# A change to a kernel

A Trainium2 kernel in Tile. Each change is traced through the code before it is run; then its result is given, and at the end why.

## The inputs

From the reference program:

~~~python
D_MODEL = 1024
BATCH = 1
SEQ = 1024
DEPTH = 2
BLOCK_Q = 128
EPS = 1e-6
NEG_INF = -1e30
ROPE_THETA = 10000.0
MLA_HEADS = 8
MLA_Q_RANK = 256
MLA_KV_RANK = 128
MLA_NOPE = 64
MLA_ROPE = 32
MLA_QK = MLA_NOPE + MLA_ROPE
MLA_V = 64
SB_HEADS = 8
SB_DIM = 64
SB_WIDTH = SB_HEADS * SB_DIM
FOX_HEADS = 16
FOX_DIM = 64
FOX_WIDTH = FOX_HEADS * FOX_DIM
D_FF = ((8 * D_MODEL // 3 + 255) // 256) * 256
EVEN_IN = MLA_Q_RANK + MLA_KV_RANK + MLA_ROPE + 3 * SB_WIDTH
EVEN_OUT = MLA_HEADS * MLA_V + SB_WIDTH
ODD_IN = 3 * FOX_WIDTH + FOX_HEADS
ODD_OUT = FOX_WIDTH
kernel_name = 'hybrid_mla_stickbreaking_fox_block'
_drawn_inputs = setup_inputs
def setup_inputs(seed: int = 0) -> dict:
    key = jax.random.key(seed)
    ks = iter(jax.random.split(key, 32))
    def dense(shape):
        return jax.random.normal(next(ks), shape, jnp.float32) * shape[0] ** -0.5
    def gain(n):
        return 1.0 + 0.1 * jax.random.normal(next(ks), (n,), jnp.float32)
    x = jax.random.normal(next(ks), (BATCH, SEQ, D_MODEL), jnp.float32)
    offsets = jax.random.randint(next(ks), (BATCH, 1), 0, SEQ, dtype=jnp.int32)
    positions = (offsets + jnp.arange(SEQ, dtype=jnp.int32)[None, :]).astype(jnp.int32)
    return {
        'x': x,
        'positions': positions,
        'l0_attn_norm': gain(D_MODEL),
        'l0_w_in': dense((D_MODEL, EVEN_IN)),
        'l0_mla_q_a_norm': gain(MLA_Q_RANK),
        'l0_mla_w_q_up': dense((MLA_Q_RANK, MLA_HEADS * MLA_QK)),
        'l0_mla_kv_a_norm': gain(MLA_KV_RANK),
        'l0_mla_w_kv_up': dense((MLA_KV_RANK, MLA_HEADS * (MLA_NOPE + MLA_V))),
        'l0_mla_q_norm': gain(MLA_QK),
        'l0_mla_k_norm': gain(MLA_QK),
        'l0_w_o': dense((EVEN_OUT, D_MODEL)),
        'l0_ffn_norm': gain(D_MODEL),
        'l0_w_gate': dense((D_MODEL, D_FF)),
        'l0_w_up': dense((D_MODEL, D_FF)),
        'l0_w_down': dense((D_FF, D_MODEL)),
        'l1_attn_norm': gain(D_MODEL),
        'l1_w_in': dense((D_MODEL, ODD_IN)),
        'l1_fox_f_bias': 3.0 + 0.5 * jax.random.normal(next(ks), (FOX_HEADS,), jnp.float32),
        'l1_fox_q_norm': gain(FOX_DIM),
        'l1_fox_k_norm': gain(FOX_DIM),
        'l1_w_o': dense((ODD_OUT, D_MODEL)),
        'l1_ffn_norm': gain(D_MODEL),
        'l1_w_gate': dense((D_MODEL, D_FF)),
        'l1_w_up': dense((D_MODEL, D_FF)),
        'l1_w_down': dense((D_FF, D_MODEL)),
    }
def setup_inputs(seed=0):
    import zlib
    import numpy as np
    out = dict(_drawn_inputs(seed))
    spreads = {}
    factors = {'l0_mla_q_a_norm': 5.447,
     'l0_mla_kv_a_norm': 3.097,
     'l0_mla_q_norm': 4.685,
     'l0_mla_k_norm': 4.721,
     'l1_attn_norm': 2.751,
     'l1_fox_q_norm': 5.196,
     'l1_fox_k_norm': 5.103}
    for name, (base, spread) in spreads.items():
        noise = np.random.default_rng([zlib.crc32(name.encode()), seed]).standard_normal(out[name].shape)
        drawn = base * np.exp(spread * noise) if base else spread * noise
        out[name] = __import__('jax').numpy.asarray(drawn.astype(out[name].dtype))
    for name, factor in factors.items():
        out[name] = (out[name] * factor).astype(out[name].dtype)
    return out
~~~

## The kernel

This version passes the check below. Parts that the changes do not touch are left out, as marked.

~~~python
import math
from contextlib import ExitStack
import numpy as np
import concourse.bass as bass
import concourse.tile as tile
from concourse import mybir
F32 = mybir.dt.float32
F32R = mybir.dt.float32r
BF16 = mybir.dt.bfloat16
I32 = mybir.dt.int32
AF = mybir.ActivationFunctionType
ALU = mybir.AluOpType
AX = mybir.AxisListType
PSUM = bass.MemoryType.PSUM
DRAM = bass.MemoryType.DRAM
P = 128
T = 1024
H = 512
EPS = 1e-6
NEG = -1e30
NB = T // P
VW = 65
DOWN = (3, 3, 3, 2)
ORDER = (1, 6, 5, 7, 2, 4, 3)
MU = (62, 2, 2)
BUFS = {"b4": 28, "TA": 3, "TB": 3, "C": 6, "hA": 2, "hB": 2, "r1": 1, "U2": 1, "U3": 1, "rs0": 1, "rs1": 1, "raw": 6, "S": 3, "wo": 5,
        "M": 2, "m8": 2, "mr": 2, "rd": 2, "rr": 2}
BANKS = {"pa": 2, "pb": 2, "pc": 2, "pd": 2}
AR = {"Sm": ("pa", "pb", "pc"), "sm": ("pa", "pb", "pc"), "St": ("pa", "pb", "pc")}
LAG = 12
RLAG = 7
MOFF = 56
PRE = 2
AMD = {(6, 0), (7, 0)}
FGT = 7
LATE = (0,)
PESQ = (0, 16)
EB4 = 3
SQT = "C"
VPRE = 6
GA = {0: (0, 2), 8: (0, 2), 16: (0, 1, 2, 3), 24: (0, 2)}
ROT = {"f": 2, "m": 2}
HK0 = (63, 70, 80)
HK1 = (127, 134, 144)
RINGS = {"T": ("TA", "TB"), "mt": ("S", "TB"), "hl": ("hA", "hB"), "hm": ("hA",), "s": ("hB", "b4"), "m": ("hA", "b4", "hB", "b4"), "f": ("hA", "b4", "hB", "b4"),
         "Ex": ("TA", "TB", "b4"), "Ey": ("TA", "TB", "raw"), "Ez": ("TA", "raw", "TB", "S"), "Eb": ("TA", "b4", "TB", "b4"),
         "ba": ("pa",), "bb": ("pb",), "bc": ("pc",), "pm": ("pd",), "mu": ("pc",), "Ss": ("pa", "pb"),
         **AR}
MAGIC = 12582912.0
PI_A, PI_B, PI_C = 6.28125, 1.9350051879882812e-3, 3.0199159819567529e-7
CST = {}
# ... lines 52 to 56 left out
CSTW = _off
CSTP = CST["ceil"][1]
class Steps:
    def __init__(self, gen, n, each):
        self.gen, self.due, self.each = gen, {}, each
        self.steps = range(0, n)
    def run(self, t):
        if t == self.steps[-1]:
            for _ in self.gen:
                pass
        elif t % self.each == 0:
            next(self.gen, None)
class Heads:
    def __init__(self, k, ph, n, lag, first, second, load, vsrc, oS, hooks={}, keep=False):
        self.hooks, self.keep = hooks, keep
        self.k, self.ph, self.n, self.lag, self.first, self.second, self.load = k, ph, n, lag, first, second, load
        self.vsrc, self.oS = vsrc, oS
        self.st, self.fix, self.due, self.ob = {}, {}, {}, {}
        self.steps = range(-3, n * NB + lag + 8 + 2 * RLAG)
    def later(self, k, f, *args):
        self.due.setdefault(self.step + k, []).append((f, args))
    def run(self, t):
        self.step = t
        k, n, st = self.k, self.n, self.st
        h, b = divmod(t + 3, NB)
        if h < n and b == 0:
            st[h] = {"h": h, "s": self}
            self.load(self, st[h], 0)
        if h < n and b == 6:
            self.load(self, st[h], 1)
        g, c = divmod(t - self.lag + VPRE, NB)
        if 0 <= g < n and c == 0 and g % 2 == 0:
            self.v = k.loadv(self.vsrc, g // 2)
        g, c = divmod(t - self.lag, NB)
        if 0 <= g < n and c == 0:
            if g % 2 == 0:
                self.o = [k.tl(x, "o") for x in (("rs0", "rs1") if g // 2 % 2 else ("U2", "U3"))]
            st[g].update(v=self.v, vi=g % 2, o=self.o, oS=self.oS[g // 2])
            st.pop(g - 2, None)
        h, b = divmod(t, NB)
        if 0 <= h < n:
            self.first(st[h], (b + ROT.get(self.ph, 0)) % NB, b)
        if 0 <= g < n:
            self.second(st[g], c)
        for f, args in self.due.pop(t, ()):
            f(*args)
        if t in self.hooks:
            self.hooks[t]()
def drive(*streams):
    at = min(s.steps[0] + o for s, o in streams)
    end = max(s.steps[-1] + o for s, o in streams)
    for t in range(at, end + 1):
        for s, o in streams:
            if t - o in s.steps:
                s.run(t - o)
    assert not any(s.due for s, _ in streams)
class Trunk:
    def __init__(self, tc, I, out):
        self.tc, self.nc, self.I, self.out = tc, tc.nc, I, out
        self.turn = {}
        self.rings = dict(RINGS)
    def tl(self, tag, name, shape=(P, H), dt=F32):
        if tag in self.rings:
            tag = self.ring(tag)
        return self.big.tile(list(shape), dt, name=name, tag=tag, bufs=BUFS[tag])
    def ring(self, name):
        tags = self.rings[name]
        self.turn[name] = n = self.turn.get(name, -1) + 1
        self.last = tags[n % len(tags)]
        return self.last
    def hl(self, name, shape=(P, 2, H), dt=F32R, ring="hl"):
        return self.tl(ring, name, shape, dt)
    def bank(self, name, shape=(P, H), ring="St"):
        return self.ps.tile(list(shape), F32, name=name, tag=self.ring(ring), bufs=BANKS[self.last])
    def split(self, hi, lo, src, sign=1.0):
        nc = self.nc
        if sign == 1.0:
            nc.scalar.activation(hi, src, AF.Copy)
            nc.vector.tensor_tensor(lo, src, hi.bitcast(F32), ALU.subtract)
        else:
            nc.scalar.activation(hi, src, AF.Copy, scale=sign)
            nc.vector.scalar_tensor_tensor(lo, src, sign, hi.bitcast(F32), ALU.mult, ALU.subtract)
    def add(self, o, a, b, pool=False):
        (self.nc.gpsimd if pool else self.nc.vector).tensor_tensor(o, a, b, ALU.add)
    def gadd(self, o, a, b, op):
        return self.nc.gpsimd.tensor_tensor(o, a, b, op)
    def load(self, dst, src):
        return self.nc.sync.dma_start(dst, src)
    def constants(self, es):
        tc, nc, I = self.tc, self.nc, self.I
        cp = self.cp
        c = cp.tile([P, CSTP], F32, name="cst")
        self.load(c, I["cst"][:, 0:CSTP])
        m = self.hl("cstm", (P, CSTW - CSTP), F32)
        self.load(m, I["cst"][:, CSTP:CSTW])
        self.c = lambda n: c[:, CST[n][0]:CST[n][1]]
        def cm(n):
            return m[:, CST[n][0] - CSTP:CST[n][1] - CSTP]
        self.ident = self.c("ident")
        self.identb = cp.tile([P, P], BF16, name="identb")
        nc.vector.tensor_copy(self.identb, self.ident)
        self.ceil = self.c("ceil")
        self.zi = cp.tile([P, H], F32, name="zi")
        nc.vector.memset(self.zi, 0.0)
        nc.vector.tensor_copy(self.zi[:, H - P:H], self.ident)
        self.maskk = cp.tile([P, 2 * P], BF16, name="maskkb")
        nc.vector.tensor_copy(self.maskk, cm("maskk"))
        self.maskq = cp.tile([P, P], BF16, name="maskqb")
        nc.vector.tensor_scalar(self.maskq, self.ceil, 0.0, None, ALU.min)
        self.blk = cp.tile([P, 2, 32], F32R, name="blkr")
        nc.vector.tensor_copy(self.blk, cm("blk").rearrange("p (a b) -> p a b", a=2))
        self.rblk = cp.tile([P, 32], F32R, name="rblkr")
        nc.vector.tensor_copy(self.rblk, cm("rblk"))
        self.kblk = cp.tile([P, 32], F32R, name="kblkr")
        nc.vector.tensor_copy(self.kblk, cm("kblk"))
        self.oner = cp.tile([P, P], F32R, name="oner")
        nc.vector.tensor_scalar(self.oner, self.ident, 0.0, 1.0, ALU.mult, ALU.add)
        self.one = self.oner.bitcast(F32)
        self.eps = cp.tile([P, 1], F32, name="eps")
        nc.vector.memset(self.eps, EPS)
        g = cp.tile([P, I["gains"].shape[1]], F32, name="gains")
        self.load(g, I["gains"])
        self.g = g
        self.gq = cp.tile([P, 3], F32, name="gq")
        nc.vector.tensor_scalar(self.gq[:, 0:2], g[:, 35:37], 96 ** -0.5, None, ALU.mult)
        nc.vector.tensor_scalar(self.gq[:, 2:3], g[:, 39:40], 0.125, None, ALU.mult)
        self.gn = cp.tile([P, 2], F32, name="gn")
        nc.vector.tensor_scalar(self.gn[:, 0:1], self.gq[:, 2:3], -1.0, None, ALU.mult)
        nc.vector.tensor_scalar(self.gn[:, 1:2], g[:, 40:41], -1.0, None, ALU.mult)
        self.half = cp.tile([P, P], F32R, name="halfr")
        nc.vector.tensor_copy(self.half, cm("half"))
        self.dr = es.enter_context(tc.tile_pool(name="dram", bufs=1, space=DRAM))
    def rstd(self, out, ps, n, tag="T"):
        nc = self.nc
        rows = ps.shape[0]
        y = self.tl(tag, "y", ps.shape)
        out = y if out is None else out
        t = self.tl(tag, "t", ps.shape)
        nc.scalar.activation(y, ps, AF.Abs_reciprocal_sqrt, bias=self.eps[0:rows], scale=1.0 / n)
        nc.vector.scalar_tensor_tensor(t, y, -0.5 / n, y, ALU.mult, ALU.mult)
        nc.vector.scalar_tensor_tensor(t, ps, n * EPS, t, ALU.add, ALU.mult)
        nc.vector.scalar_tensor_tensor(out, t, 1.5, y, ALU.add, ALU.mult)
        return out
    def xadds(self, xa, xb):
        X11, X12, X21, X22 = xa[0], xa[1], xb[0], xb[1]
        T1 = self.tl("T", "T1")
        self.gadd(T1, X12, X11, ALU.subtract)
        T2 = self.tl("T", "T2")
        self.gadd(T2, X22, T1, ALU.subtract)
        T3 = X12
        self.gadd(T3, X22, X12, ALU.subtract)
        T4 = self.tl("T", "T4")
        self.gadd(T4, T2, X21, ALU.subtract)
        return (1, X11), (6, T2), (5, T1), (7, T3), (2, X21), (4, T4), (3, X22)
    def xprep(self, X, i, xa, xb):
        self.xsplit(X, i, self.xadds(xa, xb))
    def xsplit(self, X, i, parts):
        for n, s in parts:
            t = self.tl("b4", "xo", (P, 2, H), F32R)
            X[n, i] = t
            self.split(t[:, 0], t[:, 1], s)
    def pair(self, w, nk, X, evac, first=None, acc=None):
        nc = self.nc
        raw = []
        for b in range(4):
            t = self.tl("raw", "raw", (P, 4, P))[:, 0:nk]
            self.load(t, w[:, b])
            raw.append(t)
        A11, A12, A21, A22 = raw
        def s(name):
            return self.tl("S", name, (P, 4, P))[:, 0:nk]
        S1 = s("S1")
        self.gadd(S1, A21, A22, ALU.add)
        S2 = s("S2")
        self.gadd(S2, S1, A11, ALU.subtract)
        S3 = s("S3")
        self.gadd(S3, A11, A21, ALU.subtract)
        S4 = s("S4")
        self.gadd(S4, A12, S2, ALU.subtract)
        A = {}
        src = {1: A11, 6: S2, 5: S1, 7: S3, 2: A12, 4: A22, 3: S4}
        for n in ORDER:
            t = self.tl("hl" if first and n in ORDER[5:] else "wo", "wo", (P, 2, 4, P), F32R)
            self.split(t[:, 0, 0:nk], t[:, 1, 0:nk], src[n], -1.0 if n == 4 else 1.0)
            A[n] = t
        if first or acc is None:
            r1 = self.tl("r1", "r1")
            U2 = self.tl("U2", "U2")
            U3 = self.tl("U3", "U3")
        if first:
            return self.kmajor(A, X, first, evac, r1, U2, U3)
        ba, bb, bc = [self.bank(n, ring=n) for n in ("ba", "bb", "bc")]
        def prod(n, bank, first):
            m = 0
            for k in range(nk):
                for a, b in ((0, 0), (0, 1), (1, 0)):
                    nc.tensor.matmul(bank, A[n][:, a, k], X[n, k][:, b], start=first and m == 0,
                                     stop=m == 3 * nk - 1, skip_group_check=True)
                    m += 1
        if acc is not None:
            r = {}
            def plus(ti, hf, bank):
                if (ti, hf) not in r:
                    r[ti, hf] = acc(ti, hf)
                nc.vector.tensor_tensor(r[ti, hf], bank, r[ti, hf], ALU.add)
            prod(1, ba, True)
# ... lines 263 to 268 left out
            plus(1, 1, bc)
            prod(7, bb, False)
            plus(1, 1, bb)
            evac(1, 1, r[1, 1])
            prod(2, ba, False)
            plus(0, 0, ba)
            evac(0, 0, r[0, 0])
            prod(4, bb, False)
            plus(1, 0, bb)
            evac(1, 0, r[1, 0])
            prod(3, bc, False)
            plus(0, 1, bc)
            evac(0, 1, r[0, 1])
            return
        prod(1, ba, True)
        nc.scalar.copy(r1, ba)
        prod(6, bb, True)
        nc.vector.tensor_tensor(U2, bb, r1, ALU.add)
        prod(5, bc, True)
        prod(7, bb, False)
        nc.vector.tensor_tensor(U3, bb, r1, ALU.add)
        prod(2, ba, False)
        evac(0, 0, ba, None)
        evac(1, 1, bc, U3)
        prod(4, bb, False)
        evac(1, 0, bb, r1)
        prod(3, bc, False)
        evac(0, 1, bc, U2)
    def kmajor(self, A, X, ks, evac, r1, U2, U3):
        nc = self.nc
        bank = {n: self.bank(f"P{n}", ring=r) for n, r in
                ((1, "ba"), (6, "bb"), (5, "bc"), (7, "bb"), (2, "ba"), (4, "pm"), (3, "bc"))}
        for m, k in enumerate(ks):
            for n in ORDER:
                for i, (a, b) in enumerate(((0, 0), (0, 1), (1, 0))):
                    nc.tensor.matmul(bank[n], A[n][:, a, k], X[n, k][:, b], start=m == 0 and i == 0,
                                     stop=m == len(ks) - 1 and i == 2, skip_group_check=True)
        nc.scalar.copy(r1, bank[1])
        nc.vector.tensor_tensor(U2, bank[6], r1, ALU.add)
        nc.vector.tensor_tensor(U3, bank[7], U2, ALU.add)
        evac(0, 0, bank[2], r1)
        evac(1, 1, bank[5], U3)
        nc.vector.tensor_tensor(U2, bank[5], U2, ALU.add)
        evac(1, 0, bank[4], U3)
        evac(0, 1, bank[3], U2)
    def emul(self, out, bank, add, m):
        nc = self.nc
        if add is None:
            nc.vector.tensor_tensor(out, bank, m, ALU.mult)
        else:
            nc.vector.tensor_tensor(out, bank, add, ALU.add)
            self.gadd(out, out, m, ALU.mult)
    def spill_hl(self, dst, hf, c, lo_pool=False, swap=False, ring="hl", gain=None):
        nc = self.nc
        t = self.hl("sp", ring=ring)
        hi, lo = (t[:, 1], t[:, 0]) if swap else (t[:, 0], t[:, 1])
        nc.scalar.activation(hi, c, AF.Copy, scale=1.0 if gain is None else gain)
        if gain is not None:
            nc.vector.scalar_tensor_tensor(lo, c, gain, hi.bitcast(F32), ALU.mult, ALU.subtract)
        elif lo_pool:
            self.gadd(lo, c, hi.bitcast(F32), ALU.subtract)
        else:
            nc.vector.tensor_tensor(lo, c, hi.bitcast(F32), ALU.subtract)
        nc.sync.dma_start(dst.rearrange("l p t -> p l t")[:, :, hf * H:(hf + 1) * H], t.bitcast(F32))
    def entry(self, gcol):
        return {"X": {}, "g": gcol, "rs": [self.tl(f"rs{h}", f"rs{h}", dt=F32R if gcol == 16 else F32) for h in range(2)], "n": 0}
    def absorb(self, e, i, x, out=None):
        if e["g"] not in LATE:
            self.squares(e, x, out)
        nc = self.nc
        q = []
        for a, k in enumerate((i, i + 4)):
            row = []
            pr = self.hl("xg2", dt=F32) if out == "hl" else None
            for h in range(2):
                c = x[a][h]
                y = pr[:, h] if out == "hl" else self.tl("C", "xg")
                gain = self.g[:, e["g"] + k:e["g"] + k + 1]
                if 2 * a + h in GA[e["g"]]:
                    nc.scalar.activation(y, c, AF.Copy, scale=gain)
                else:
                    nc.vector.tensor_scalar(y, c, gain, None, ALU.mult)
                row.append(y)
            q.append(row)
        self.xprep(e["X"], i, q[0], q[1])
        if e["g"] in LATE:
            self.squares(e, x, out)
        if i == 3:
            self.norms(e)
    def squares(self, e, x, out):
        nc = self.nc
        for a in range(2):
            for h in range(2):
                first = e["n"] < 2
                pe = e["g"] in PESQ
                sq = e["rs"][h] if first and not pe else self.tl(SQT if out is True else "T", "sq")
                nc.scalar.activation(sq, x[a][h], AF.Square)
                if pe:
                    if e["n"] == 0:
                        e["pm"] = self.bank("pmr", ring="pm")
                    nc.tensor.matmul(e["pm"][64 * h:64 * h + 64], self.one[:, 0:64], sq, start=first, stop=e["n"] > 13,
                                     skip_group_check=True)
                elif not first:
                    self.add(e["rs"][h], e["rs"][h], sq)
                e["n"] += 1
    def eps_rows(self, e):
        nc = self.nc
        for h in range(2):
            v = self.tl("T", "ev", (64, H))
            nc.vector.tensor_scalar(v, e["pm"][64 * h:64 * h + 64], EPS / 1024, EPS * EPS, ALU.mult, ALU.add)
            t = e["rs"][h]
            nc.scalar.copy(t[0:64], v)
            nc.vector.tensor_tensor(t[64:P], v, t[0:64].bitcast(F32), ALU.subtract)
    def from_eps(self, em):
        nc = self.nc
        out = []
        for h in range(2):
            pm = self.bank("pme", ring="pm")
            nc.tensor.matmul(pm, self.oner, em[h], start=True, stop=True)
            n = 64 * EPS
            y = self.tl("T", "ye")
            t = self.tl("T", "te")
            nc.scalar.activation(y, pm, AF.Abs_reciprocal_sqrt, scale=1.0 / n)
            nc.vector.scalar_tensor_tensor(t, y, -0.5 / n, y, ALU.mult, ALU.mult)
            nc.vector.tensor_tensor(t, pm, t, ALU.mult)
            r = self.tl(f"rs{h}", f"rs{h}")
            nc.vector.scalar_tensor_tensor(r, t, 1.5, y, ALU.add, ALU.mult)
            out.append(r)
        return out
    def norms(self, e):
        if e["g"] == 16:
            return self.eps_rows(e)
        if e["g"] in PESQ:
            r = self.rstd(None, e["pm"], 1024)
            for h in range(2):
                for b in range(2):
                    self.nc.scalar.copy(e["rs"][h][64 * b:64 * b + 64], r[64 * h:64 * h + 64])
            return
        for h in range(2):
            t = self.hl("ahl")
            self.split(t[:, 0], t[:, 1], e["rs"][h])
            pm = self.bank("pmr", ring="pm")
            self.ssq_mm(pm, self.oner, t, True, True)
            self.rstd(e["rs"][h], pm, 1024)
    def enter(self, src, gcol):
        e = self.entry(gcol)
        for i in range(4):
            q = []
            for k in (i, i + 4):
                x = self.tl("b4" if i < EB4 else "hl", "x", (P, 2, H))
                for h in range(2):
                    self.load(x[:, h], src[k * P:(k + 1) * P, h * H:(h + 1) * H])
                q.append([x[:, 0], x[:, 1]])
            self.absorb(e, i, q, True)
        return e["X"], e["rs"]
    def sq_hl(self, c):
        nc = self.nc
        sq = self.tl("T", "sqh")
        nc.scalar.activation(sq, c, AF.Square)
        t = self.hl("sqhl")
        nc.vector.tensor_copy(t[:, 0], sq)
        self.gadd(t[:, 1], sq, t[:, 0].bitcast(F32), ALU.subtract)
        return t
    def ssq_mm(self, ps, lhsT, t, start, stop):
        nc = self.nc
        nc.tensor.matmul(ps, lhsT, t[:, 0], start=start, stop=False, skip_group_check=True)
        nc.tensor.matmul(ps, lhsT, t[:, 1], start=False, stop=stop, skip_group_check=True)
    def ssq_full(self, ps, lhsT, c, start, stop, tag="T"):
        sq = self.tl(tag, "sqf")
        self.nc.scalar.activation(sq, c, AF.Square)
        self.nc.tensor.matmul(ps, lhsT.bitcast(F32), sq, start=start, stop=stop, skip_group_check=True)
    def vtile(self, ring):
        t = self.hl("vhl", (P, 4, 2, 2, VW), ring=ring)
        for l in range(2):
            self.nc.gpsimd.memset(t[:, :, :, l, 64:VW].bitcast(F32), 1.0 - l)
        return t
    def v_rows(self, dst, hf, c):
        nc = self.nc
        pm = self.bank("pmv", (P, 4, 2, 64), ring="pm")
        for b in range(4):
            nc.tensor.transpose(pm[:, b].rearrange("p a d -> p (a d)"), c[:, b * P:(b + 1) * P], self.ident)
        t = self.vtile("hl")
        nc.scalar.activation(t[:, :, :, 0, 0:64], pm, AF.Copy)
        nc.vector.tensor_tensor(t[:, :, :, 1, 0:64], pm, t[:, :, :, 0, 0:64].bitcast(F32), ALU.subtract)
        nc.sync.dma_start(dst[:, hf * 4:hf * 4 + 4], t.bitcast(F32))
    def rope_tables(self):
        nc, I, d = self.nc, self.I, self.dr
        pos = d.tile([16, T], I32, name="posr")
# ... lines 457 to 463 left out
        for name, quarter in (("cos", 1), ("sin", 0)):
            k = self.tl("T", f"k{name}", (P, P))
            nc.vector.tensor_scalar(k, ang, 0.5 / math.pi, 0.25 * quarter, ALU.mult, ALU.add)
            nc.vector.tensor_scalar(k, k, MAGIC, None, ALU.add)
            nc.vector.tensor_scalar(k, k, MAGIC, None, ALU.subtract)
            r = self.tl("T", f"r{name}", (P, 2, P))
            r0 = r[:, 0]
# ... lines 471 to 478 left out
            sc = d.tile([2, 16, T], F32, name=f"{name}d")
# ... lines 480 to 482 left out
    def rope_load(self):
        out = []
        for sc, name in zip(self.tabs, ("cos", "sin")):
            t = self.tl("b4", name, (P, T))
            for i in range(4):
                self.load(t[32 * i:32 * i + 32], sc)
            out.append(t)
        self.cos, self.sin = out
    def rotate(self, out, src, hf):
        nc = self.nc
        sl = slice(hf * H, (hf + 1) * H)
        sw = self.tl("mt", "sw")
        nc.vector.stream_shuffle(sw, src, list(range(16, 32)) + list(range(16)))
        self.gadd(sw, sw, self.sin[:, sl], ALU.mult)
        self.gadd(out, src, self.cos[:, sl], ALU.mult)
        self.gadd(out, out, sw, ALU.add)
    def layer0_in(self):
        nc, I, tc = self.nc, self.I, self.tc
        d = self.dr
        self.mq = d.tile([6, 2, P, T], F32, name="mq")
        self.mk = d.tile([6, 2, P, T], F32, name="mk")
        self.sq = d.tile([4, 2, P, T], F32, name="sq")
        self.sk = d.tile([4, 2, P, T], F32, name="sk")
        self.vS = d.tile([8, P, NB, 2, 2, VW], F32, name="vS")
        X, rs = self.enter(I["xT"], 0)
        w = I["w0in"]
        craw = d.tile([2, P, T], F32, name="craw")
        kraw = d.tile([2, P, T], F32, name="kraw")
        def ev_raw(dst):
            def f(ti, hf, bank, add):
                c = self.tl("C", "c")
                self.emul(c, bank, add, rs[hf])
                nc.sync.dma_start(dst[ti, :, hf * H:(hf + 1) * H], c)
            return f
        def ev_hl(dst, j):
            def f(ti, hf, bank, add):
                c = self.tl("C", "c")
                self.emul(c, bank, add, rs[hf])
                self.spill_hl(dst[j + ti], hf, c)
            return f
        def ev_v(j):
            def f(ti, hf, bank, add):
                c = self.tl("C", "c")
                self.emul(c, bank, add, rs[hf])
                self.v_rows(self.vS[j + ti], hf, c)
            return f
        self.pair(w[0], 4, X, ev_raw(craw), first=(0, 1, 2, 3))
        self.rope_tables()
        self.pair(w[1], 4, X, ev_raw(kraw))
        for j in (0, 2):
            self.pair(w[2 + j // 2], 4, X, ev_hl(self.sq, j))
            if j == 0:
                self.latents(craw, kraw)
        for j in (0, 2):
            self.pair(w[4 + j // 2], 4, X, ev_hl(self.sk, j))
        for j in (0, 2):
            self.pair(w[6 + j // 2], 4, X, ev_v(4 + j))
        self.craw, self.kraw = craw, kraw
    def latents(self, craw, kraw):
        nc = self.nc
        self.nS = self.dr.tile([3, 2, P, 2, H], F32, name="nS")
        for i, n, src, gcol in ((0, 2, craw, 32), (2, 1, kraw, 34)):
            for h in range(2):
                ps = self.bank("psn", ring="pm")
                cs = []
                for k in range(n):
                    c = self.tl("C", "cs")
                    self.load(c, src[k, :, h * H:(h + 1) * H])
                    self.ssq_full(ps, self.one, c, k == 0, k == n - 1)
                    cs.append(c)
                r = self.rstd(None, ps, n * P)
                for k in range(n):
                    nc.vector.scalar_tensor_tensor(cs[k], cs[k], self.g[:, gcol + k:gcol + k + 1], r, ALU.mult, ALU.mult)
# ... lines 556 to 559 left out
        nc, I = self.nc, self.I
# ... lines 561 to 578 left out
        def normed(i, n, h):
            row = []
            for k in range(n):
                t = self.tl("b4", "n", (P, 2, H), F32R)
                self.load(t.bitcast(F32), self.nS[i + k, h])
                row.append(t)
            return row
        def up(wh, rhs):
            ps = self.bank("psu", ring="mu")
            n, m = 3 * len(rhs), 0
            for k, r in enumerate(rhs):
                for a, b in ((0, 0), (0, 1), (1, 0)):
                    nc.tensor.matmul(ps, wh(a, k), r[:, b], start=m == 0, stop=m == n - 1)
                    m += 1
            return ps
        def spread(rr, j):
            pb = self.bank("pb", ring="mu")
            nc.tensor.matmul(pb, sel[:, j], rr, start=True, stop=True)
            return pb
# ... lines 598 to 617 left out
        def place(h, which, g, us, rr):
            dst = self.mq if which == 0 else self.mk
            gq = self.gq if which == 0 else self.g[:, 37:39]
            u = us[0]
            nc.vector.tensor_scalar(u, u, gq[:, 1:2], None, ALU.mult)
            self.rotate(u, u, h)
            for n in (1, 2):
                nc.vector.scalar_tensor_tensor(us[n], us[n], gq[:, 0:1], spread(rr, n), ALU.mult, ALU.mult)
                self.spill_hl(dst[2 * g + n - 1], h, us[n], lo_pool=True, ring="hm")
            nc.vector.tensor_tensor(u, u, spread(rr, 0), ALU.mult)
            self.spill_hl(dst[4 + g], h, u, lo_pool=True, ring="hm")
# ... lines 629 to 666 left out
    def layer1_in(self, e):
        nc, I, tc = self.nc, self.I, self.tc
        d = self.dr
        self.fq = d.tile([8, 2, P, T], F32, name="fq")
        self.fk = d.tile([8, 2, P, T], F32, name="fk")
        self.vF = d.tile([8, P, NB, 2, 2, VW], F32, name="vF")
        X, em = e["X"], e["rs"]
# ... lines 674 to 699 left out
        def ev_v(j):
            def f(ti, hf, bank, add):
                c = self.tl("C", "c")
                self.emul(c, bank, add, rs[hf])
                self.v_rows(self.vF[j + ti], hf, c)
            return f
# ... lines 706 to 716 left out
    def forget(self, X, rs):
        nc, I, d = self.nc, self.I, self.dr
        self.crow = d.tile([2, 16, T], F32, name="crow")
        def ft(name, shape, dt=F32):
            return self.tl("T", name, shape, dt)
        wf = self.tl("T", "wf", (P, 8, 16))
# ... lines 723 to 725 left out
        self.split(wh[:, :, 0:16], wh[:, :, 32:48], wf)
        def mm(ps, n, base, start, stop):
            for k in range(4):
                for b in range(2):
                    nc.tensor.matmul(ps, wh[:, base + k], X[n, k][:, b], start=start and k == 0 and b == 0,
                                     stop=stop and k == 3 and b == 1, skip_group_check=True)
# ... lines 732 to 740 left out
        fz = d.tile([16, T], F32, name="fz")
        flog = d.tile([16, T], F32, name="flog")
# ... lines 743 to 754 left out
        nc.scalar.activation(e, e, AF.Exp, scale=-1.0)
# ... lines 756 to 759 left out
        nc.scalar.activation(u, l, AF.Exp, scale=-1.0)
# ... lines 761 to 764 left out
        last = self.cp.tile([16, 1], F32, name="flast")
        ncr = d.tile([16, T], F32, name="ncr")
# ... lines 767 to 779 left out
        hl = ft("fchl", (P, 2, P), F32R)
        self.split(hl[:, 0], hl[:, 1], g)
        for i in range(2):
            nc.sync.dma_start(self.crow[i].rearrange("h (b t) -> (h b) t", b=NB), hl[:, i].bitcast(F32))
    def operand(self, name, lo, hi):
        t = self.tl("b4", name, (P, T), F32R)
        self.load(t[0:64].bitcast(F32), lo)
        self.load(t[64:P].bitcast(F32), hi)
        return t
    def loadv(self, src, j):
        v = []
        for b in range(0, NB, 3):
            n = min(3, NB - b)
            t = self.tl("b4", "v", (P, 3, 2, 2, VW), F32R)[:, 0:n]
            self.load(t.bitcast(F32), src[j, :, b:b + n])
            v.append(t)
        return v
    def fixed(self, s, name, h, row):
        key = (name, h % 4)
        if key not in s.fix:
            t = self.tl("b4", f"{name}{key[1]}", (P, T), F32R)
            n = P - row
            self.nc.vector.tensor_scalar(t[row:P], self.one[0:n, 0:1].broadcast_to([n, T]), 0.0, None, ALU.mult)
            s.fix[key] = t
            return t, True
        return s.fix[key], False
# ... lines 806 to 825 left out
    def mla_load(self, s, a, part):
# ... lines 827 to 830 left out
        for n, src, m in ((("QH", self.mq, 0), ("KH", self.mk, 0)) if part == 0 else
# ... lines 832 to 835 left out
            self.load(t[0:64].bitcast(F32), src[h // 2, m, r])
            self.load(t[64:96].bitcast(F32), src[4 + h // 4, m, rr])
            o[n] = t
        if part == 0:
# ... lines 840 to 843 left out
    def chunks(self, w):
        for hf in range(1 + (w > H)):
            c0 = hf * H
            c1 = min(c0 + H, w)
            yield hf, c0, c1, min(T, -(-c1 // 256) * 256)
    def scores_max(self, a, i, b):
# ... lines 850 to 853 left out
        M = a["M"]
        lhs, rhs = a["max"]
        for hf, c0, c1, e1 in self.chunks(w):
            S = self.bank("Sm", ring="Sm")
# ... lines 858 to 861 left out
            if diag:
                nc.tensor.matmul(S[:, n - P:n], self.identb, self.maskq, start=False, stop=True, skip_group_check=True)
            m = i + 4 * hf
            nc.vector.tensor_reduce(M[:, m:m + 1], S[:, 0:n], AX.X, ALU.max)
        if b == NB - 1:
# ... lines 867 to 869 left out
            mr = self.tl("mr", "mr", (NB, P), F32R)
            nc.scalar.copy(mr, pt)
            nc.scalar.dma_start(a["mrow"].bitcast(F32), mr.bitcast(F32))
    def softmax_block(self, a, j):
        nc = self.nc
        q0 = j * P
        for hf in range(q0 // H, 2):
# ... lines 877 to 880 left out
            S = self.bank("St", ring="St")
# ... lines 882 to 886 left out
            if diag:
                w = q0 + P - s
                nc.tensor.matmul(S[:, o:o + w], self.identb, self.maskk[:, 2 * P - w:2 * P], start=False, stop=True,
                                 skip_group_check=True)
            E = self.tl("T", "E")
            nc.scalar.activation(E[:, o:H], S[:, o:H], AF.Exp)
            t = self.hl("p", ring=a["s"].ph)
            ph, pl = t[:, 0], t[:, 1]
            nc.scalar.activation(ph[:, o:H], S[:, o:H], AF.Exp)
            nc.vector.tensor_tensor(pl[:, o:H], E[:, o:H], ph[:, o:H].bitcast(F32), ALU.subtract)
            a["s"].later(2, self.pv, a, j, hf, o, ph, pl)
    def pv(self, a, j, hf, o, ph, pl):
        nc = self.nc
        if j == 0 and hf == 0:
            a["O"] = [self.bank(f"O{h}", ring="pm") for h in range(2)]
        v = a["v"][j // 3][:, j % 3, a["vi"]]
        last = j == 4 * hf + 3
        for m, (l, p) in enumerate(((0, ph), (1, ph), (0, pl))):
            nc.tensor.matmul(a["O"][hf][0:VW, o:H], v[:, l], p[:, o:H], start=j == 0 and m == 0,
                             stop=last and m == 2, skip_group_check=True)
        if last:
            self.finish(a, hf)
    def finish(self, a, hf):
# ... lines 910 to 913 left out
        if a["s"].ph == "s":
            nc.scalar.copy(o[r:r + 64], O[0:64])
            if a["vi"] == 1:
                nc.sync.dma_start(a["oS"][:, cols], o)
            return
        if hf == 0:
            a["dn"] = self.tl("b4", "dn", (P, T))
        nc.scalar.copy(a["dn"][64:65, cols], O[64:65])
        nc.vector.tensor_copy(o[r:r + 64], O[0:64])
        if hf == 0:
            return
        if a["vi"] == 0:
            a["s"].rd = self.dr.tile([2, T], F32, name="rd", tag="rd", bufs=2)
# ... lines 927 to 931 left out
    def invert(self, a, rc):
        nc = self.nc
        self.tc.keep_in_program_order(nc.vector.reciprocal(rc, rc))
        rr = self.dr.tile([2, T], F32, name="rr", tag="rr", bufs=2)
        nc.gpsimd.dma_start(rr.rearrange("a (p k) -> p a k", k=NB), rc)
        rb = self.tl("b4", "rb", (P, T))
        for i in range(2):
            nc.gpsimd.dma_start(rb[64 * i:64 * i + 64], rr[i].unsqueeze(0).broadcast_to([64, T]))
        a["s"].later(RLAG, self.scale, a, rb)
    def scale(self, a, rb):
        nc = self.nc
        for hf in range(2):
            o = a["o"][hf]
            self.gadd(o, o, rb[:, hf * H:(hf + 1) * H], ALU.mult)
            if a["s"].keep and a["h"] == a["s"].n - 1:
                continue
            nc.gpsimd.dma_start(a["oS"][:, hf * H:(hf + 1) * H], o)
    def stick_load(self, s, a, part):
        if part:
            return
        h = a["h"]
        r = slice((h % 2) * 64, (h % 2) * 64 + 64)
        q, k = self.sq[h // 2], self.sk[h // 2]
        a.update(QA=self.operand("QA", q[0, r], q[1, r]),
                 KA=self.operand("KA", k[0, r], k[0, r]),
                 KB=self.operand("KB", k[1, r], k[1, r]), A={}, At={})
    def atile(self, a, i):
        n, o = {7: (0, 0), 6: (1, 0), 0: (1, 7), 5: (2, 0), 1: (2, 6), 4: (3, 0), 2: (3, 5), 3: (4, 0)}[i]
        if n not in a["At"]:
            a["At"][n] = self.tl("b4", f"A{n}", (P, T))
        a["A"][i] = a["At"][n][:, o * P:(o + i + 1) * P]
        return a["A"][i]
    def stick_block(self, a, i, b):
# ... lines 965 to 967 left out
        A = self.atile(a, i)
        om = {}
        for hf, c0, c1, e1 in self.chunks(w):
            S = self.bank("Sz", ring="Ss")
            for t, n in ((a["KA"], 0), (a["KB"], 1)):
                nc.tensor.matmul(S[:, 0:e1 - c0], a["QA"][:, i * P:(i + 1) * P], t[:, c0:e1], start=n == 0,
                                 stop=n == 1, skip_group_check=True)
            nc.scalar.activation(A[:, c0:c1], S[:, 0:c1 - c0], AF.Sigmoid, scale=0.125)
            om[hf] = self.tl("TA", "om")
            nc.scalar.activation(om[hf][:, 0:c1 - c0], S[:, 0:c1 - c0], AF.Sigmoid, scale=-0.125)
        up = None
        for hf, c0, c1, e1 in reversed(list(self.chunks(w))):
            R = self.tl("C", "R")
# ... lines 981 to 990 left out
    def stick_out(self, a, j):
        nc = self.nc
        for hf in range(j // 4, 2):
            S = self.bank("Sa", ring="Ss")
            i0 = max(j, 4 * hf)
            o = (i0 - 4 * hf) * P
            for i in range(i0, 4 * hf + 4):
                nc.tensor.transpose(S[:, (i - 4 * hf) * P:(i - 4 * hf + 1) * P], a["A"][i][:, j * P:(j + 1) * P],
                                        self.ident)
            t = self.hl("p", ring=a["s"].ph)
            ph, pl = t[:, 0], t[:, 1]
            self.split(ph[:, o:H], pl[:, o:H], S[:, o:H])
            a["s"].later(1, self.pv, a, j, hf, o, ph, pl)
    def out_x(self, X, oS, i, last=None):
        q = []
        for k in (2 * i, 2 * i + 1):
            if last is not None and k % 2:
                q.append(last)
                continue
            x = self.tl("b4", "o2", (P, T))
            self.load(x, oS[k])
            q.append((x[:, 0:H], x[:, H:T]))
        self.xprep(X, i, q[0], q[1])
    def out_proj(self, w, X, res, dst, e, order):
        nc = self.nc
        for p in range(4):
            got = {}
            def place(ti, hf):
                return slice((p + 4 * ti) * P, (p + 4 * ti + 1) * P), slice(hf * H, (hf + 1) * H)
            def start(ti, hf):
                if ti not in got:
                    got[ti] = self.hl("res", dt=F32)
                r = got[ti][:, hf]
                self.load(r, res[place(ti, hf)])
                return r
            def done(ti, hf, r):
                nc.sync.dma_start(dst[place(ti, hf)], r)
                got[ti, hf] = r
            def f(ti, hf, bank, add):
                r = start(ti, hf)
                if add is not None:
                    self.gadd(r, r, add, ALU.add)
                nc.vector.tensor_tensor(r, bank, r, ALU.add)
                done(ti, hf, r)
            if p == 0:
                self.pair(w[p], 4, X, f, first=order)
            else:
                self.pair(w[p], 4, X, done, acc=start)
            self.absorb(e, p, [[got[t, h] for h in range(2)] for t in range(2)])
    def ffn(self, l, e, src, dst, nxt):
        nc, I = self.nc, self.I
        hS = self.dr.tile([22, P, T], F32, name=f"hS{l}")
        X, rs = e["X"], e["rs"]
        wg, wu = I[f"w{l}g"], I[f"w{l}u"]
        early = []
        def hadds(i):
            q = []
            for k in (2 * i, 2 * i + 1):
                t = self.hl("hld", dt=F32)
                self.load(t.rearrange("p a b -> p (a b)"), hS[k])
                q.append((t[:, 0], t[:, 1]))
            return self.xadds(*q)
        for i in range(11):
            s2 = {}
            def fg(ti, hf, bank, add):
                c = self.tl("C", "s")
                self.emul(c, bank, add, rs[hf])
                nc.scalar.activation(c, c, AF.Silu)
                self.gadd(c, c, rs[hf], ALU.mult)
                s2[ti, hf] = c
            def fu(ti, hf, bank, add):
                s = s2[ti, hf]
                if add is None:
                    nc.vector.tensor_tensor(s, bank, s, ALU.mult)
                else:
                    u = self.tl("T", "u")
                    nc.vector.tensor_tensor(u, bank, add, ALU.add)
                    self.gadd(s, s, u, ALU.mult)
                nc.sync.dma_start(hS[2 * i + ti, :, hf * H:(hf + 1) * H], s)
            self.pair(wg[i], 4, X, fg, first=i == 0 and (0, 1, 2, 3))
            if i == 10:
                for k in range(PRE):
                    early.append(hadds(k))
            self.pair(wu[i], 4, X, fu)
        acc = {}
        base = 0
        for c, nk in enumerate(DOWN):
            X = {}
            for i in range(nk):
                self.xsplit(X, i, early.pop(0) if early else hadds(base + i))
            end = c == len(DOWN) - 1
            for p in range(4):
                got = {}
                def place(ti, hf):
                    return slice((p + 4 * ti) * P, (p + 4 * ti + 1) * P), slice(hf * H, (hf + 1) * H)
                def start(ti, hf):
                    key = (p, ti, hf)
                    if c == 0:
                        if p == 0 or (p == 1 and ti == 0):
                            acc[key] = self.tl("C", "acc")
                        else:
                            if (p, ti, 1 - hf) not in acc:
                                acc[p, ti] = self.tl("b4", "acc2", (P, 2, H))
                            acc[key] = acc[p, ti][:, hf]
                        self.load(acc[key], src[place(ti, hf)])
                    return acc[key]
                def done(ti, hf, r):
                    if end:
                        nc.sync.dma_start(dst[place(ti, hf)], r)
                        got[ti, hf] = r
                def f(ti, hf, bank, add):
                    r = start(ti, hf)
                    if add is not None:
                        self.gadd(r, r, add, ALU.add)
                    nc.vector.tensor_tensor(r, bank, r, ALU.add)
                    done(ti, hf, r)
                if p == 0:
                    self.pair(I[f"w{l}d{c}"][p], nk, X, f, first=tuple(range(nk)))
                else:
                    self.pair(I[f"w{l}d{c}"][p], nk, X, done, acc=start)
                if end and nxt is not None:
                    self.absorb(nxt, p, [[got[t, h] for h in range(2)] for t in range(2)], "hl")
            base += nk
    def run(self):
        tc, nc, I = self.tc, self.nc, self.I
        with ExitStack() as es:
            self.cp = es.enter_context(tc.tile_pool(name="const", bufs=1))
            self.big = es.enter_context(tc.tile_pool(name="big", bufs=1))
            self.ps = es.enter_context(tc.tile_pool(name="psum", bufs=1, space=PSUM))
            self.constants(es)
            d = self.dr
            self.rows = d.tile([4, T], F32, name="rows")
            nc.sync.dma_start(self.rows, I["rows"])
            oS = d.tile([8, P, T], F32, name="oS0")
            x1 = d.tile([T, T], F32, name="x1")
            x2 = d.tile([T, T], F32, name="x2")
            x3 = d.tile([T, T], F32, name="x3")
            oS1 = d.tile([8, P, T], F32, name="oS1")
            self.layer0_in()
            X = {}
            m = Heads(self, "m", 8, LAG, self.scores_max, self.softmax_block, self.mla_load, self.vS, oS, {
                HK0[0]: lambda: self.out_x(X, oS, 2), HK0[1]: lambda: self.out_x(X, oS, 3), HK0[2]: lambda: self.out_x(X, oS, 0)},
                True)
            drive((Steps(self.mla_up(), MU[0], MU[1]), MU[2]),
                  (Heads(self, "s", 8, 8, self.stick_block, self.stick_out, self.stick_load, self.vS[4:8], oS[4:8]), 0),
                  (m, MOFF))
            self.out_x(X, oS, 1, m.o)
            e = self.entry(8)
            self.out_proj(I["w0o"], X, I["xT"], x1, e, (2, 3, 0, 1))
            n = self.entry(16)
            self.ffn(0, e, x1, x2, n)
            self.layer1_in(n)
            X = {}
            m = Heads(self, "f", 16, LAG, self.scores_max, self.softmax_block, self.fox_load, self.vF, oS1, {
                HK1[0]: lambda: self.out_x(X, oS1, 0), HK1[1]: lambda: self.out_x(X, oS1, 1),
                HK1[2]: lambda: self.out_x(X, oS1, 2)}, True)
            drive((m, 0))
            self.out_x(X, oS1, 3, m.o)
            e = self.entry(24)
            self.out_proj(I["w1o"], X, x2, x3, e, (0, 1, 2, 3))
            self.ffn(1, e, x3, self.out, None)
def _pairs(W, tiles, kt1, kt2):
    ks1 = np.concatenate([np.arange(k * P, (k + 1) * P) for k in kt1])
    ks2 = np.concatenate([np.arange(k * P, (k + 1) * P) for k in kt2])
    out = np.empty((len(tiles), P, 4, len(kt1), P), W.dtype)
    for i, (c1, c2) in enumerate(tiles):
        for b, (c, ks) in enumerate(((c1, ks1), (c1, ks2), (c2, ks1), (c2, ks2))):
            out[i, :, b] = W[ks][:, c].reshape(len(kt1), P, P).transpose(1, 0, 2)
    return out
def _cols(start):
    return np.arange(start, start + P)
def _constants():
    c = np.zeros((P, CSTW), np.float32)
    def put(n, a):
        c[:, CST[n][0]:CST[n][1]] = a.reshape(P, -1)
# ... lines 1166 to 1178 left out
def layouts(a):
    W = {k: np.asarray(v) for k, v in a.items()}
    o = {"xT": np.ascontiguousarray(W["x"][0].T), "positions": W["positions"], "cst": _constants(),
         "rows": np.repeat(np.array([[1.0], [1.0], [-1.0], [0.0]], np.float32), T, 1)}
    lo, hi = [0, 1, 2, 3], [4, 5, 6, 7]
    kr = np.tile(np.arange(384, 416), 4)
    tiles = [(_cols(0), _cols(128)), (_cols(256), kr)]
    tiles += [(_cols(416 + 256 * i), _cols(416 + 256 * i + 128)) for i in range(6)]
    o["w0in"] = _pairs(W["l0_w_in"], tiles, lo, hi)
    nope = np.concatenate([np.arange(96 * h, 96 * h + 64) for h in range(8)])
    rope = np.concatenate([np.arange(96 * h + 64, 96 * h + 96) for h in range(8)])
# ... lines 1190 to 1192 left out
    o["wkvup"] = np.ascontiguousarray(W["l0_mla_w_kv_up"][:, np.concatenate([kn, kn + 64])])
    o["w1in"] = _pairs(W["l1_w_in"], [(_cols(256 * i), _cols(256 * i + 128)) for i in range(12)], lo, hi)
    o["w1f"] = np.ascontiguousarray(W["l1_w_in"][:, 3072:3088].reshape(8, P, 16).transpose(1, 0, 2))
    out_tiles = [(_cols(P * p), _cols(P * (p + 4))) for p in range(4)]
    for l in range(2):
        o[f"w{l}o"] = _pairs(W[f"l{l}_w_o"], out_tiles, [0, 2, 4, 6], [1, 3, 5, 7])
        ff = [(_cols(256 * i), _cols(256 * i + 128)) for i in range(11)]
        o[f"w{l}g"] = _pairs(W[f"l{l}_w_gate"], ff, lo, hi)
        o[f"w{l}u"] = _pairs(W[f"l{l}_w_up"], ff, lo, hi)
        b = 0
        for c, nk in enumerate(DOWN):
            o[f"w{l}d{c}"] = _pairs(W[f"l{l}_w_down"], out_tiles, [2 * (b + i) for i in range(nk)],
                                    [2 * (b + i) + 1 for i in range(nk)])
            b += nk
    g = np.zeros((P, 42), np.float32)
    def tall(n):
        return W[n].reshape(-1, P).T
# ... lines 1210 to 1212 left out
    for c, n in ((35, "l0_mla_q_norm"), (37, "l0_mla_k_norm")):
        g[:, c] = np.tile(W[n][:64], 2)
        g[:, c + 1] = np.tile(W[n][64:], 4)
    g[:, 39], g[:, 40] = np.tile(W["l1_fox_q_norm"], 2), np.tile(W["l1_fox_k_norm"], 2)
# ... lines 1217 to 1225 left out
def kernel(**inputs):
    import concourse.bacc as _bacc
    from concourse.bass_utils import run_bass_kernel_spmd as _run
    nc = _bacc.Bacc("TRN2", target_bir_lowering=False, num_devices=1)
    arrays, I = {}, {}
    for name, a in layouts(inputs).items():
        arrays[f"in_{name}_dram"] = a
        I[name] = nc.dram_tensor(f"in_{name}_dram", a.shape, mybir.dt.from_np(a.dtype), kind="ExternalInput").ap()
    out = nc.dram_tensor("out_0_dram", (T, T), F32, kind="ExternalOutput").ap()
# ... lines 1235 to 1239 left out
~~~

## The check

Each version is built for the chip and then run in the instruction-level simulator with its race detector on. The run must end, and the outputs must be finite and agree with the reference within bounds. A version can fail by a data race, a semaphore race, a deadlock, NaN or inf, wrong values, a read of memory that it has not written, or a refusal by the build. The simulator fills memory that was never written with NaN and refuses most reads of bytes that still belong to an earlier tile. Tile gives a tile its slot at its first write; tiles of one tag take their slots in the order in which the code first writes them, while other ready work may be reordered; a deadlock over slots is found when the kernel is built. The race detector takes semaphore waits and drains, with what follows from them, as order. Queue order serves between TensorE's matmuls and transposes, except in the row-tile case below; on another engine it does not order a compute instruction's write after an earlier compute instruction's read, whatever the distance. It also counts as data races, when nothing orders them, two engines on one PSUM bank and 32-partition quadrant, reads included; two matmuls from different row tiles of one tiling mode into one bank and quadrant; and two Pool instructions in which different Q7 cores both read or both write the same 16 partitions, the cores being counted from each operand's start partition. A wait on an engine's compute instruction covers its earlier compute instructions. Most reads of SBUF or PSUM bytes last written under another tensor's name are refused, padding included.

## Change 1, to the kernel above

~~~diff
--- before.py
+++ after.py
@@ -128,8 +128,17 @@
         return self.tl(ring, name, shape, dt)
     def bank(self, name, shape=(P, H), ring="St"):
         return self.ps.tile(list(shape), F32, name=name, tag=self.ring(ring), bufs=BANKS[self.last])
-    def split(self, hi, lo, src, sign=1.0):
-        nc = self.nc
+    def split(self, hi, lo, src, sign=1.0, ps=False):
+        nc = self.nc
+        if ps:
+            nc.scalar.activation(hi, src, AF.Copy, scale=sign)
+            b = self.bank("hp", tuple(src.shape), ring="pm")
+            nc.scalar.copy(b, hi.bitcast(F32))
+            if sign == 1.0:
+                nc.vector.tensor_tensor(lo, src, b, ALU.subtract)
+            else:
+                nc.vector.scalar_tensor_tensor(lo, src, sign, b, ALU.mult, ALU.subtract)
+            return
         if sign == 1.0:
             nc.scalar.activation(hi, src, AF.Copy)
             nc.vector.tensor_tensor(lo, src, hi.bitcast(F32), ALU.subtract)
@@ -208,14 +217,14 @@
         T4 = self.tl("T", "T4")
         self.gadd(T4, T2, X21, ALU.subtract)
         return (1, X11), (6, T2), (5, T1), (7, T3), (2, X21), (4, T4), (3, X22)
-    def xprep(self, X, i, xa, xb):
-        self.xsplit(X, i, self.xadds(xa, xb))
-    def xsplit(self, X, i, parts):
+    def xprep(self, X, i, xa, xb, ps=False):
+        self.xsplit(X, i, self.xadds(xa, xb), ps)
+    def xsplit(self, X, i, parts, ps=False):
         for n, s in parts:
             t = self.tl("b4", "xo", (P, 2, H), F32R)
             X[n, i] = t
-            self.split(t[:, 0], t[:, 1], s)
-    def pair(self, w, nk, X, evac, first=None, acc=None):
+            self.split(t[:, 0], t[:, 1], s, ps=ps)
+    def pair(self, w, nk, X, evac, first=None, acc=None, ps=False):
         nc = self.nc
         raw = []
         for b in range(4):
@@ -237,7 +246,7 @@
         src = {1: A11, 6: S2, 5: S1, 7: S3, 2: A12, 4: A22, 3: S4}
         for n in ORDER:
             t = self.tl("hl" if first and n in ORDER[5:] else "wo", "wo", (P, 2, 4, P), F32R)
-            self.split(t[:, 0, 0:nk], t[:, 1, 0:nk], src[n], -1.0 if n == 4 else 1.0)
+            self.split(t[:, 0, 0:nk], t[:, 1, 0:nk], src[n], -1.0 if n == 4 else 1.0, ps)
             A[n] = t
         if first or acc is None:
             r1 = self.tl("r1", "r1")
@@ -332,7 +341,7 @@
         nc.sync.dma_start(dst.rearrange("l p t -> p l t")[:, :, hf * H:(hf + 1) * H], t.bitcast(F32))
     def entry(self, gcol):
         return {"X": {}, "g": gcol, "rs": [self.tl(f"rs{h}", f"rs{h}", dt=F32R if gcol == 16 else F32) for h in range(2)], "n": 0}
-    def absorb(self, e, i, x, out=None):
+    def absorb(self, e, i, x, out=None, ps=False):
         if e["g"] not in LATE:
             self.squares(e, x, out)
         nc = self.nc
@@ -350,7 +359,7 @@
                     nc.vector.tensor_scalar(y, c, gain, None, ALU.mult)
                 row.append(y)
             q.append(row)
-        self.xprep(e["X"], i, q[0], q[1])
+        self.xprep(e["X"], i, q[0], q[1], ps)
         if e["g"] in LATE:
             self.squares(e, x, out)
         if i == 3:
@@ -1035,8 +1044,8 @@
             if p == 0:
                 self.pair(w[p], 4, X, f, first=order)
             else:
-                self.pair(w[p], 4, X, done, acc=start)
-            self.absorb(e, p, [[got[t, h] for h in range(2)] for t in range(2)])
+                self.pair(w[p], 4, X, done, acc=start, ps=True)
+            self.absorb(e, p, [[got[t, h] for h in range(2)] for t in range(2)], ps=True)
     def ffn(self, l, e, src, dst, nxt):
         nc, I = self.nc, self.I
         hS = self.dr.tile([22, P, T], F32, name=f"hS{l}")
@@ -1077,7 +1086,7 @@
         for c, nk in enumerate(DOWN):
             X = {}
             for i in range(nk):
-                self.xsplit(X, i, early.pop(0) if early else hadds(base + i))
+                self.xsplit(X, i, early.pop(0) if early else hadds(base + i), True)
             end = c == len(DOWN) - 1
             for p in range(4):
                 got = {}
@@ -1107,9 +1116,9 @@
                 if p == 0:
                     self.pair(I[f"w{l}d{c}"][p], nk, X, f, first=tuple(range(nk)))
                 else:
-                    self.pair(I[f"w{l}d{c}"][p], nk, X, done, acc=start)
+                    self.pair(I[f"w{l}d{c}"][p], nk, X, done, acc=start, ps=True)
                 if end and nxt is not None:
-                    self.absorb(nxt, p, [[got[t, h] for h in range(2)] for t in range(2)], "hl")
+                    self.absorb(nxt, p, [[got[t, h] for h in range(2)] for t in range(2)], "hl", ps=True)
             base += nk
     def run(self):
         tc, nc, I = self.tc, self.nc, self.I
~~~

### Trace

1. The diff, hunk by hunk.
- `split` gains `ps=False`. With `ps` it writes `hi` on ScalarE, takes `b = self.bank("hp", tuple(src.shape), ring="pm")` (ring `pm`, tag `pd`, 2 slots), copies `hi` into `b` on ScalarE, and subtracts `b` on VectorE.
- `xprep`, `xsplit` and `pair` pass `ps` on. `pair` splits seven weight tiles of shape (P, nk, P).
- `absorb` passes `ps` to `xprep`.
- `out_proj`: `ps=True` for pairs p=1..3 and every `absorb`.
- `ffn`: `True` for every `xsplit` of the down chunks, `ps=True` for down pairs p=1..3 and for `absorb(nxt, ...)`.

2. Arguments. `self.split(..., -1.0 if n == 4 else 1.0, ps)` puts `ps` fifth after `hi, lo, src, sign`, as declared. `xsplit(X, i, parts, True)` matches. `absorb(nxt, p, ..., "hl", ps=True)` leaves `out` at "hl". In `bank`, `tag=self.ring(ring)` is evaluated before `BANKS[self.last]`, so `last` is "pd" and bufs is 2. These calls line up.

3. Shapes. A weight source is `[:, 0:nk]` of (P, 4, P), so `b` is (P, 4, P), (P, 3, P) or (P, 2, P): 2048, 1536 or 1024 bytes per partition, each within a 2048-byte bank. DOWN = (3, 3, 3, 2) gives the smaller two. `hi = t[:, 0, 0:nk]` has the same shape. An activation source is (P, 512), also 2048 bytes. `.shape` is already taken of tiles (`ps.shape`) and of an AP (`I["gains"].shape`). Total PSUM stays 2+2+2+2 = 8 banks, because no tag or slot is added.

4. Operand legality. The ScalarE copy writes fp32 to PSUM, the 4-byte dtype that the Trainium skill's PSUM page requires for writes. VectorE reads `src` from SBUF and `b` from PSUM. The same page warns that a second PSUM tensor input reads as zeros, so is `src` ever in PSUM? Sources are `raw`, `S`, `T1`/`T2`/`T4`, `xg`, `xg2` and `hld`, all from `self.big`. Only one input is in PSUM. No Pool instruction receives `b`: the `gadd` calls in `xadds` precede the split and use SBUF sources.

5. Values. `hi` is the F32R-rounded source. `b` is a Copy of its float32 view, so it holds those values. For n == 4, `hi` is the rounded -src and `lo = src*(-1) - b`, the old formula. With sign 1.0 the explicit `scale=sign` is a multiplication by one. Nothing differs from the former `hi`/`lo` pair.

6. Who writes `b` before it is read? `nc.scalar.copy(b, ...)` covers the whole shape under the name `hp`, and the subtraction reads exactly that shape. Padding of the 1536- and 1024-byte tiles is never read. Both ScalarE instructions touch `hi`, a read after a write on one engine, but they go through a tracked tile, so Tile inserts the wait. The copy into `b` and the VectorE read are likewise a tracked dependency, and the next owner of the slot waits for the release.

7. Slots of `pd` in `out_proj`, gcol 8 or 24. At p=0, `kmajor` takes `P4` from `pd`; `evac(1, 0, bank[4], U3)` is its last reader. Then `absorb(e, 0)` takes seven `hp` one after another, each freed by its own subtraction. Pair p=1 takes seven more. `wo` has 5 slots, so the sixth split waits for product 1 of this pair. Could an `hp` be held through that wait? The slot of `t` is given by the `hi` write, which comes before the copy into `b`, so `b` is not yet taken while the wait lasts. After p=3, `norms` takes two `pmr` banks in turn, since 8 and 24 are outside `PESQ`. The attention `O` banks have been emitted and finished before `out_proj`, whose X comes from `out_x` with `ps` False.

8. Slots of `pd` in `ffn(0)`, where gcol 16 is in `PESQ`. For c=0, `xsplit` uses 3 × 7 = 21 short-lived `hp`, then `kmajor` takes `P4` after them in code order. Pairs 1..3 use 7 each. c=1 and c=2 are alike. For c=3: 14 `hp`, then `P4`, evacuated. `absorb(nxt, 0)` then runs `squares` first (16 is not in LATE), and `e["n"] == 0` opens `pmr`, which stays live until `eps_rows` at p=3. Question: does one held slot out of two block the `hp` stream? From here the only other `pd` tiles are `hp`, live one at a time in code order: 7 in absorb 0, then 7+7 for each of p=1, 2, 3, or 49 in all. Live peak is `pmr` plus one = 2.

9. Would that need strict rotation to fail? A rotating slot would make the second `hp` wait for `pmr`, which needs later work. Allocation is from a free pool, though. The kernel itself depends on this: `fixed` tiles stay live in `b4` across all heads while more than 28 other `b4` tiles pass through. `hp` reuses the free slot and no cycle forms. Each `hp` release needs only its own `hi`, `src` and already-slotted `lo`, never a later instruction.

10. PSUM bank conflicts. While matmuls accumulate `pmr` in one `pd` bank, ScalarE and VectorE use the other; products use `pa`, `pb` and `pc`. Two live tiles never share a bank. The skill says ScalarE and VectorE writes leave `has_written` alone; the next matmul users `P4`, `pmr` and `pme` begin with `start` on their first matmul, so stale `hp` bits or data do not enter sums. The two halves of `pmr` are in separate quadrants, and for each half `start=first` is true at n = 0 and 1.

11. `eps_rows` reads `pmr` and frees it before `from_eps` takes `pme`. `ffn(1)` has `nxt` None, so there is no long `pmr` there. `enter` and the gate/up pairs keep `ps` False. The left-out lines of `pair` lie among the accumulate products; those printed use the three product banks, and their hidden part is not judged.

12. Weighing. No fault followed from the printed lines. The riskiest access is the ScalarE write of `hp` into `pd` while `pmr` holds the other slot during c=3 of `ffn(0)`. It is closed by the subtraction that immediately frees each `hp`, with a peak of two live tiles against `"pd": 2`. The forecast is that the build finds slots and the values agree with the reference.

Verdict before the run: it passes the check (chance of passing: 88 in 100).

### Result

The version deadlocked.

~~~text
DeadlockException: Deadlock detected!
Tile raw_6956 (needed by I-6957, InstDMACopy from kernel.py::153) is waiting for a slot of tag 'raw' (without tag= or offset=, a tile's tag is its name) of pool 'big' (bufs=6); all of that tag's slots are held by raw_6731, raw_6733, raw_6737, raw_6950, raw_6952, raw_6954.
Tile S4_6745 (needed by I-6746, InstTensorTensor from kernel.py::151) is waiting for a slot of tag 'S' of pool 'big' (bufs=3); all of that tag's slots are held by S1_6739, S2_6741, S3_6743.
Tile wo_6772 (needed by I-6773, InstActivation from kernel.py::134) is waiting for a slot of tag 'wo' (without tag= or offset=, a tile's tag is its name) of pool 'big' (bufs=5); all of that tag's slots are held by wo_6747, wo_6752, wo_6757, wo_6762, wo_6767.
Tile xo_6696 (needed by I-6697, InstActivation from kernel.py::134) is waiting for a slot of tag 'b4' of pool 'big' (bufs=28); all of that tag's slots are held by xo_6152, xo_6155, xo_6158, xo_6161, xo_6164, xo_6167, xo_6170, xo_6326, xo_6329, xo_6332, xo_6335, xo_6338, xo_6341, xo_6344, xo_6459, xo_6462, xo_6465, xo_6468, xo_6471, xo_6474, xo_6477, xo_6497, xo_6500, xo_6503, xo_6506, xo_6509, xo_6512, xo_6515.
Tile res_7235 (needed by I-7236, InstDMACopy from kernel.py::153) is waiting for a slot of tag 'hB' of pool 'big' (bufs=2); all of that tag's slots are held by res_6797, res_7016.
Tile res_7240 (needed by I-7241, InstDMACopy from kernel.py::153) is waiting for a slot of tag 'hA' of pool 'big' (bufs=2); all of that tag's slots are held by res_6802, res_7021.
If the tiles on a line above must be live at the same time, raise bufs= for their tag or give some of them another tag.
  line 1244, in kernel: with tile.TileContext(nc, schedule_with_timeline_sim=True) as tc:
~~~

## Trying a fix

Tag `pd` has no line in the message, because its next tile waits on data. In `out_proj` the 28 `xo` held in `b4` are X from `out_x`, 4 x 7. `xo_6696` is the first `xo` of `absorb(e, 0)`; it needs a product of pair p=3 to release an X tile. Its `hp` follows its `hi`. Pair p=1's `hp` tiles come later in `pd` order, so none is written: the five `wo` lack `lo`, and `wo_6772`, the sixth, waits. No product runs, so p=3 is never reached. `ps=True` on that pair set this off. In `ffn(0)`, chunk c=3 repeats it: 14 X, 5 `acc2` and 7 `xo` leave 2 of 28, one `acc2` frees, and `absorb(nxt, 1)` wants 7. A repair can keep weight `hp` out from behind such `absorb` tiles; dropping it there keeps every activation split.

~~~diff
--- before.py
+++ after.py
@@ -1045,5 +1045,5 @@
                 self.pair(w[p], 4, X, f, first=order)
             else:
-                self.pair(w[p], 4, X, done, acc=start, ps=True)
+                self.pair(w[p], 4, X, done, acc=start)
             self.absorb(e, p, [[got[t, h] for h in range(2)] for t in range(2)], ps=True)
     def ffn(self, l, e, src, dst, nxt):
@@ -1117,5 +1117,5 @@
                     self.pair(I[f"w{l}d{c}"][p], nk, X, f, first=tuple(range(nk)))
                 else:
-                    self.pair(I[f"w{l}d{c}"][p], nk, X, done, acc=start, ps=True)
+                    self.pair(I[f"w{l}d{c}"][p], nk, X, done, acc=start, ps=not end or nxt is None)
                 if end and nxt is not None:
                     self.absorb(nxt, p, [[got[t, h] for h in range(2)] for t in range(2)], "hl", ps=True)
~~~

Pairs 1 to 3 of `out_proj`, and of chunk c=3 in `ffn(0)`, no longer use `pd`, so their products can release `b4` for the waiting `absorb` tiles. Elsewhere weight `hp` tiles follow only tiles that earlier products serve. In `ffn(0)` the peak on `pd` is `pmr` plus one `hp`, against two slots. No space is added. What remains is an ordering through left-out lines or a fault that the early stop of the build hid; both look unlikely. Chance of passing: 87 in 100.

The patched version passed the check.

The run confirms that the two lines together remove the deadlock and that the outputs agree; the patched version was not run on a chip. The patch cures the fault. It gives up the PSUM copy for weight splits in `out_proj` and in `ffn(0)` at c=3. The second line was not tested alone, and its pair p=1 may not need it: the seven `xo` of `absorb(nxt, 0)` fit the nine free slots.

## Why change 1 failed

The check's rule decides the case: tiles of one tag are first written in the order of the code, however many slots are free. Before the change, the weight splits of pairs 1 to 3 took no tile of a tag that `absorb`'s splits were waiting to write. Those splits could wait for `b4` while the products went on. The shared `pd` tag turned that harmless wait into a cycle.

On a chip. The build stops while the instructions are being ordered, so no program exists and nothing reaches a chip.

The trace in hindsight. Step 7 went wrong: it ran seven `hp` of `absorb(e, 0)` "one after another, each freed by its own subtraction". It tested the weights' `hi` tag, `wo`, but never the `hi` tag of `absorb`, which comes from `self.tl("b4", "xo", (P, 2, H), F32R)`. Seven operands times four k-tiles is 28, equal to `"b4": 28`, and pairs up to p=3 read them.

Step 9's "no cycle forms" and "never a later instruction" are false for the same reason: `hp` needs `hi`, and `hi` needs a slot that pair 3 frees. Free slots in `pd` do not help when the order of first writes is fixed.

Step 8 counted `pd` only, and so missed the count of `b4` at c=3 of `ffn(0)`, where `absorb(nxt, 1)` runs out partway, ahead of pair 2's `hp` (that site was not run alone). Step 12's peak of two live tiles therefore proves no progress.

To carry over. When a change gives a new shared-tag tile to work that used to wait harmlessly for a slot, count the slots of its input's tag too. If that input waits for a later consumer, check whether the consumer now needs the shared tag behind it in code order.
